# A change to a kernel

A Trainium2 kernel in raw Bass. Each change is traced through the code before it is run; then its result is given, and at the end why.

## The inputs

From the reference program:

~~~python
D_MODEL = 1024
BATCH = 1
SEQ = 256
DEPTH = 1
GRID_W = 64
CTX_LEN = 256
N_MIXERS = 2
A_HEADS = 4
A_DK = 128
A_DV = 256
N_DIR = 2
CHUNK = 64
D_FF = 2816
EPS = 1e-6
A_PROJ = 2 * A_HEADS * A_DK + A_HEADS * A_DV + D_MODEL + 2 * N_DIR * A_HEADS
N_A = sum(1 for i in range(DEPTH) if i % N_MIXERS == 0)
N_B = DEPTH - N_A
DEPTH_2 = 2
N_A_LAYERS = DEPTH_2 // 2
N_B_LAYERS = DEPTH_2 - N_A_LAYERS
N_SUBLAYERS = 3
GLA_HEADS = 4
GLA_DK = D_MODEL // 2 // GLA_HEADS
GLA_DV = D_MODEL // GLA_HEADS
GLA_GATE_RANK = 16
GLA_TAU = 16.0
GLA_CHUNK = 64
MLA_HEADS = 8
QK_NOPE = 128
QK_ROPE = 64
V_HEAD = 128
KV_LORA = 256
Q_LORA = 384
ROPE_THETA = 10000.0
Q_BLOCK = 128
MAX_POS_OFFSET = 1024
_drawn_inputs = setup_inputs
def setup_inputs(seed=0):
    out = dict(first_inputs(seed))
    for name, value in second_inputs(seed + 1).items():
        if name != "x":
            out[name + "_2"] = value
    return out
def setup_inputs(seed=0):
    import zlib
    import numpy as np
    out = dict(_drawn_inputs(seed))
    spreads = {}
    factors = {'g_ffn': 3.145,
     'a_head_gain': 5.197,
     'f_b_conv': 8.0,
     'kv_cond_b_2': 8.0,
     'mla_g_q_2': 3.983}
    for name, (base, spread) in spreads.items():
        noise = np.random.default_rng([zlib.crc32(name.encode()), seed]).standard_normal(out[name].shape)
        drawn = base * np.exp(spread * noise) if base else spread * noise
        out[name] = __import__('jax').numpy.asarray(drawn.astype(out[name].dtype))
    for name, factor in factors.items():
        out[name] = (out[name] * factor).astype(out[name].dtype)
    return out
~~~

## The kernel

This version passes the check below. Parts that the changes do not touch are left out, as marked.

~~~python
import concourse.bass as bass
from concourse import mybir
from contextlib import ExitStack
import numpy as np
D, SEQ, FF = 1024, 256, 2816
P = 128
DT = D // P
FT = FF // P
HEADS, DK, DV, CHUNK = 4, 128, 256, 64
MLA_HEADS, ROPE, Q_LORA = 8, 64, 384
EPS = 1e-6
TILES = 16
CW = TILES * P
# ... lines 14 to 19 left out
N_CHUNKS = C_FFN[-1] + FFN_CHUNKS
EARLY = [C_FFN[1], C_GLA, C_FFN[2], C_FFN[3], C_FFN[4]]
NORMAL = [c for c in range(N_CHUNKS) if c not in EARLY and c - 1 not in EARLY]
STREAM = list(range(N_CHUNKS))
# ... lines 24 to 28 left out
FIRST_MODS = 16
N_UNITS = N_MOD - FIRST_MODS
COND_UNITS = M_COND[0] - FIRST_MODS
RAW_SLOTS, HI_SLOTS = 5, 4
# ... lines 33 to 56 left out
def build(nc, w_stream, m_stream, w_gup, xT, ctxT, c_cols, c_row, c2_row, cols_d, const_d,
          pos_d, out_d):
    f32, f32r, i32 = mybir.dt.float32, mybir.dt.float32r, mybir.dt.int32
    ALU, ACT, AX = mybir.AluOpType, mybir.ActivationFunctionType, mybir.AxisListType
    LN_EXP = "natural_log_exp_and_others"
    ctx = ExitStack()
    with ctx:
# ... lines 64 to 66 left out
        def sem(name):
            if name not in sems:
                sems[name] = ctx.enter_context(nc.semaphore(name))
            return sems[name]
        raw = sb("raw", [P, RAW_SLOTS, CW])
# ... lines 72 to 75 left out
        X = sb("X", [P, 2, D])
        hh = sb("hh", [P, DT, 2, SEQ], f32r)
        hhi, hlo = hh[:, :, 0], hh[:, :, 1]
# ... lines 79 to 108 left out
        mrow = at("mrow", 4, [4, FIRST_MODS * P])
        hid_hi = at("hid_hi", 8, [P, FT, SEQ], f32r)
        hid_lo = at("hid_lo", 8 + FT, [P, FT, SEQ], f32r)
        XF = at("XF", 36, [P, DT, SEQ])
# ... lines 113 to 155 left out
        SQF = at("SQF", 52, [P, DT, SEQ])
# ... lines 157 to 167 left out
        banks = ctx.enter_context(nc.psum_tensor("bank", [P, 8, 512], f32))
        bank = [banks[:, b] for b in range(8)]
# ... lines 170 to 176 left out
        ident, ones = cst("ident"), cst("ones")
        cb2, crow = cst("sel"), cst("madd")
        s_raw = [sem(f"raw_loaded{j}") for j in range(RAW_SLOTS)]
        s_hi, s_lo, s_pe = sem("chunk_rounded"), sem("chunk_rest"), sem("chunk_used")
# ... lines 181 to 184 left out
        def w_hi(c, a, b):
            if c in EARLY or c - 1 in EARLY:
                return whx[:, int(c not in EARLY), a:b]
            return whi[:, hi_slot(c), a:b]
        def hi_free(c):
            if c in EARLY or c - 1 in EARLY:
                n = EARLY.index(c if c in EARLY else c - 1)
                return ((s_pe, C_FFN[0] + FT + 8), (s_pe, C_FFN[1] + FT + 8), (s_st, 3 * HEADS),
                        (s_pe, C_FFN[2] + FT + 8), (s_pv, MLA_HEADS))[n]
            n = NORMAL.index(c) - HI_SLOTS
            return (s_pe, NORMAL[n] + 1) if n >= 0 else None
        def w_lo(c, a, b):
            return wlo[:, c % RAW_SLOTS, a:b]
        units, units_ahead = [0], {}
        THIRD = COND_UNITS + 2
        def unit_slot(u):
            return u % 2 if u < THIRD else (2, 0, 1)[(u - THIRD) % 3]
        def unit_ahead(u):
            return next((v for v in range(u - 1, -1, -1) if unit_slot(v) == unit_slot(u)),
                        COND_UNITS - 1 if u == THIRD else None)
        def unit_loads(u):
# ... lines 206 to 211 stand in the diff
            act.wait_ge(s_raw[c % RAW_SLOTS], 16 * (c // RAW_SLOTS + 1))
            if hi_free(c):
                act.wait_ge(*hi_free(c))
            nc.scalar.activation(w_hi(c, 0, CW), raw[:, c % RAW_SLOTS], ACT.Copy).then_inc(s_hi, 1)
        def dve_split(dve, c):
            if c >= N_CHUNKS:
                return
            units_ahead[c] = units[0]
            dve.wait_ge(s_hi, c + 1)
            nc.vector.tensor_tensor(w_lo(c, 0, CW), raw[:, c % RAW_SLOTS], w_hi(c, 0, CW).bitcast(f32),
                                    ALU.subtract).then_inc(s_lo, 1)
        def mm(out, lhsT, rhs, start):
            return nc.tensor.matmul(out, lhsT, rhs, start=start, stop=True, skip_group_check=True)
        def mm3(out, c, s, rhi, rlo, start):
            wh, wl = w_hi(c, s * P, (s + 1) * P), w_lo(c, s * P, (s + 1) * P)
            mm(out, wh, rhi, start)
            mm(out, wh, rlo, False)
            return mm(out, wl, rhi, False)
        def mm3w(out, c, w, hi, lo, start):
            wh, wl = w_hi(c, w, w + 512), w_lo(c, w, w + 512)
            mm(out, hi, wh, start)
            mm(out, hi, wl, False)
            return mm(out, lo, wh, False)
        def mm3p(out, c, k, hi, lo, start):
            out = out.rearrange("p (c m n) -> p c m n", c=2, m=2)
            wh, wl = [w.rearrange("p c (m k n) -> p c m k n", m=2, k=DT)[:, :, :, k]
                      for w in (whx if c in EARLY else whi[:, hi_slot(c):hi_slot(c) + 2], wlo[:, c % RAW_SLOTS:c % RAW_SLOTS + 2])]
            mm(out, hi, wh, start)
            mm(out, hi, wl, False)
            return mm(out, lo, wh, False)
        def mm2(out, c, s, both, start):
            mm(out, w_hi(c, s * P, (s + 1) * P), both.rearrange("p a n -> p (a n)"), start)
            return mm(out[:, 0:SEQ], w_lo(c, s * P, (s + 1) * P), both[:, 0], False)
        s_h = sem("input_tile_split")
        s_hhi = sem("input_tile_rounded")
        def pe_pair(pe, c, bk, hi=hhi, lo=hlo, last=True, wait=None, between=None):
            pe.wait_ge(s_lo, c + 1)
            for m in range(2):
                if m and between:
                    between()
                for k in range(DT):
                    if m == 0 and wait is not None:
                        pe.wait_ge(s_h, wait + k + 1)
# ... lines 255 to 269 stand in the diff
                for g in range(4):
                    k = k0 + g
                    ins = mm3w(o, c, g * 512, his[n](k), los[n](k), k == 0)
            ins.then_inc(s_pe, 1)
        s_yb = sem("out_group_ready")
        GROUPS = [(t, h) for t in range(2) for h in range(2)]
        def out_bank(t, h):
            return bank[2 * t + h][:]
# ... lines 278 to 282 left out
        def pe_out_chunk(pe, c, k0, hi, lo, first, fourth=None):
            for g in range(2):
                for t, h in GROUPS:
                    if fourth is not None and (t, h, g) == (1, 1, 0):
                        pe.wait_ge(*fourth)
                    ins = mm3w(out_bank(t, h), c, g * D + h * 512, tok(hi, k0 + g, t), tok(lo, k0 + g, t),
# ... lines 289 to 293 left out
        def pe_out_last(pe, c0, k0, hi, lo, order=TAIL, first=lambda: None, second=lambda: None, mid=None):
            for i, n in order:
                t, h = GROUPS[i]
# ... lines 297 to 300 left out
                for g in range(2):
# ... lines 302 to 304 left out
                    ins = mm3w(out_bank(t, h), c0 + n, g * D + h * 512, tok(hi, k, t), tok(lo, k, t), False)
# ... lines 306 to 309 left out
        def pe_out_long(pe, c0, k0, hi, lo, ready=lambda n: None, pre=lambda half: None):
            for i, n in LONG_TAIL:
                t, h = GROUPS[i]
                if (i, n) == (0, n):
                    pe.wait_ge(s_lo, c0 + n + 1)
# ... lines 315 to 317 left out
                for g in range(2):
                    k = k0 + 2 * n + g
                    ins = mm3w(out_bank(t, h), c0 + n, g * D + h * 512, tok(hi, k, t), tok(lo, k, t), False)
# ... lines 321 to 325 left out
        s_sq, s_stat, s_rstd, s_ln = sem("squares"), sem("mean_square"), sem("rstd"), sem("log_mean_square")
        NORMS = [8, 8] + [2] * 4 + [2] + [3]
        N_X1, N_CTX, N_GHEAD, N_KVL, N_QL = 0, 1, 2, 6, 7
        def sq(n):
            return SQF if n < N_KVL else SQL
        def act_squares(act, n, src, wait=None, table=True):
            if table:
                act.preload_act_table_set(LN_EXP)
            for j in range(NORMS[n]):
                if wait is not None:
                    act.wait_ge(*wait(j))
# ... lines 337 to 342 stand in the diff
                pe.wait_ge(s_ln, n)
            for j in range(NORMS[n]):
                pe.wait_ge(s_sq, before + j + 1)
                ins = mm(bank[7][:, (n % 2) * SEQ:(n % 2 + 1) * SEQ], ones, sq(n)[:, j], j == 0)
            ins.then_inc(s_stat, 1)
        def act_rstd(act, n, dim):
            act.wait_ge(s_stat, n + 1)
            if n:
                act.wait_ge(s_rstd, n)
            nc.scalar.activation(lnt[:], bank[7][:, (n % 2) * SEQ:(n % 2 + 1) * SEQ], ACT.Ln, bias=eps[:, 0:1],
                                 scale=1.0 / dim).then_inc(s_ln, 1)
            act.wait_ge(s_ln, n + 1)
# ... lines 355 to 359 left out
        def link(dve, ins):
            vsteps[0] += 1
            ins.then_inc(s_vstep, 1)
            dve.wait_ge(s_vstep, vsteps[0])
# ... lines 364 to 371 left out
        for _name in ("x1", "ctx", "f0", "f1", "gla", "f2", "f3", "kv", "mla", "f4"):
            MODULATED[_name] = _n
            _n += 8 if _name in ("x1", "ctx") else 4 if _name == "kv" else 11
        def dve_modulate(dve, n, A, sh, stage, src, hi=hhi, lo=hlo):
            u0 = U[stage]
            dve.wait_ge(s_rstd, n + 1)
            for j in range(DT + 1):
                if j < DT:
                    if u0 or j >= 3:
                        dve.wait_ge(s_h, u0 + max(j - 2, 0))
                    nc.vector.scalar_tensor_tensor(out=T[:, j % 3], in0=src[:, j], scalar=A(j), in1=rs(n),
                                                   op0=ALU.mult, op1=ALU.mult).then_inc(s_t, 1)
                if j:
                    k = j - 1
                    dve.wait_ge(s_hhi, u0 + k + 1)
# ... lines 387 to 397 stand in the diff
            _n += 4 if _name == "kv" else 8 if _name in ("x1", "ctx", "lstm_y", "gla_y", "mla_y") else 12
        PIECES = ((0, 2), (2, 4), (4, 6), (6, 8))
        def first_ready(name, k):
            return U[name] + k // 2 + 1
        def second_ready(name, k):
            return U[name] + len(PIECES) + k + 1
# ... lines 404 to 425 left out
        def xrow(t, h):
            return X[:, t, h * 512:(h + 1) * 512]
# ... lines 428 to 434 left out
        def pe_pre(pe, pre, t, halves=(0, 1)):
            for half in halves:
                pe.wait_ge(s_xn, 4 * PRES.index(pre) + 2 * t + half + 1)
                for j in range(4 * half, 4 * half + 4):
# ... lines 439 to 442 left out
                    nc.tensor.transpose(turned(t, j), XN[:, j * P:(j + 1) * P], ident).then_inc(s_tpn, 1)
        def pe_turn_out(pe, t):
            for j in range(DT):
                if j % 4 == 0:
                    pe.wait_ge(s_xu, XU["f4"] + 2 * t + j // 4 + 1)
                nc.tensor.transpose(bank[(6, 4)[t] + j // 4][:, (j % 4) * P:(j % 4 + 1) * P],
                                    X[:, t, j * P:(j + 1) * P], ident).then_inc(s_tpn, 1)
# ... lines 450 to 452 left out
        def dve_half(dve, n):
            dve.wait_ge(s_xsq, OTHERS.index(n) + 1)
            nc.vector.tensor_scalar(uu[:, n:n + 1], ss[:, n, 0:1], 1.0 / D, EPS, ALU.mult, ALU.add).then_inc(s_uu, 1)
# ... lines 456 to 458 left out
        def act_row_rstd(act, n, src, wait, out=False, between=None):
# ... lines 460 to 479 left out
        def act_boundary(act, stage):
            pre = NEXT[stage]
            for t in range(2):
# ... lines 483 to 500 left out
                else:
                    act.wait_ge(s_tpn, turned_from(None) + 8 * t + 8)
                    nc.scalar.activation(OUT[:, 4:8, t * P:(t + 1) * P], four(bank[(7, 5)[t]][:]),
                                         ACT.Copy).then_inc(s_fo, 1)
# ... lines 505 to 511 left out
        def act_scaled(act, name, t, tiles):
            m0, _, q = PRE[name]
            p0 = turned_from("f3" if name == "kv" else name)
            act.wait_ge(s_h, U[name] + (2 if name == "kv" else len(PIECES)) * t)
# ... lines 516 to 521 left out
        def dve_scaled(dve, name, tiles):
            m0, _, q = PRE[name]
            dve.wait_ge(s_tpn, turned_from(name) + bank_turned(0, tiles[-1]))
# ... lines 525 to 528 left out
        def dve_first_piece(dve, name, i):
# ... lines 530 to 535 left out
            nc.vector.tensor_copy(part(hhi), TX[:, a:b]).then_inc(s_hhi, 1)
            dve.wait_ge(s_hhi, U[name] + i + 1)
            nc.vector.tensor_tensor(part(hlo), TX[:, a:b], part(hhi).bitcast(f32), ALU.subtract).then_inc(s_h, 1)
# ... lines 539 to 547 left out
        def dve_kv_piece(dve, t, b):
            t0, u0 = MODULATED["kv"] + 2 * t, U["kv"] + 2 * t
# ... lines 550 to 552 left out
            dve.wait_ge(s_hhi, u0 + b + 1)
            nc.vector.tensor_tensor(part(klo), TX[:, 4 * b:4 * b + 4], part(khi).bitcast(f32),
                                    ALU.subtract).then_inc(s_h, 1)
        def dve_second_tiles(dve, name):
            t0, u0 = MODULATED[name] + 3, U[name] + len(PIECES)
            for j in range(DT + 1):
                if j < DT:
                    dve.wait_ge(s_t, t0 + j + 1)
                    nc.vector.tensor_copy(tok(hhi, j, 1), TX[:, j]).then_inc(s_hhi, 1)
                if j:
                    k = j - 1
                    dve.wait_ge(s_hhi, u0 + k + 1)
                    nc.vector.tensor_tensor(tok(hlo, k, 1), TX[:, k], tok(hhi, k, 1).bitcast(f32),
                                            ALU.subtract).then_inc(s_h, 1)
# ... lines 567 to 580 left out
        def dve_update(dve, stage, t, behind=lambda h: None):
            x0 = XU[stage] + (4 if stage == "f0" else 2) * t
            for h in range(2):
                dve.wait_ge(s_tw, twc[0] - 1 + h)
                if stage in PLAIN:
                    nc.vector.tensor_tensor(xrow(t, h), xrow(t, h), TW[:, h], ALU.add).then_inc(s_xu, 1)
                else:
                    n = rn("post", stage, t)
                    dve.wait_ge(s_rr, n + 1)
                    nc.vector.scalar_tensor_tensor(out=xrow(t, h), in0=TW[:, h], scalar=rr[:, n:n + 1],
                                                   in1=xrow(t, h), op0=ALU.mult, op1=ALU.add).then_inc(s_xu, 1)
# ... lines 592 to 636 left out
        def act_gate_row(act, stage, banks):
# ... lines 638 to 641 left out
            for h in range(2):
                nc.scalar.activation(crow[:, h * 512:(h + 1) * 512], bank[banks[h]][:], ACT.Copy).then_inc(s_crow, 1)
# ... lines 644 to 655 left out
        def dve_mod_bias(dve, a, b):
            dve.wait_ge(s_mused, b - FIRST_MODS)
# ... lines 658 to 662 left out
        def dve_gate_coef(dve, stage):
            if stage in PLAIN:
                a = 16 if stage == "lstm" else 40
                dve.wait_ge(s_mused, a + 8 - FIRST_MODS)
                nc.vector.tensor_tensor(mod[:, a:a + 8], mod[:, a:a + 8], cols[:, a:a + 8], ALU.add).then_inc(s_cgo, 1)
# ... lines 668 to 685 left out
        def mcol(a):
            return lambda j: mod[:, a + j:a + j + 1]
# ... lines 688 to 697 left out
        def pe_ffn(pe, f):
            c0, name = C_FFN[f], f"f{f}"
            pe.wait_ge(s_lo, c0 + 2)
            for t in range(2):
                for k in range(DT):
                    pe.wait_ge(s_h, second_ready(name, k) if t else first_ready(name, k))
# ... lines 704 to 720 left out
            for t in range(2, FT):
                pe.wait_ge(s_lo, c0 + t + 1)
# ... lines 723 to 739 left out
            if f == 3:
                pe.wait_ge(s_h, U["kv"] + 4)
            last = FT // 2 - (2 if f > 2 else 3)
            for d in range(last):
                pe.wait_ge(s_lo, c0 + FT + d + 1)
# ... lines 745 to 752 left out
            if f > 2:
                pe.wait_ge(s_lo, c0 + FT + last + 2)
# ... lines 755 to 768 left out
        def act_ffn(act, f, rows=lambda t: None, after=()):
# ... lines 770 to 772 left out
            nc.scalar.activation(TW[:, 0], bank[4][:], ACT.Copy).then_inc(s_ub, 1)
# ... lines 774 to 778 left out
            nc.scalar.activation(TW[:, 1], bank[5][:], ACT.Copy).then_inc(s_ub, 1)
# ... lines 780 to 787 left out
            for t in range(FT):
# ... lines 789 to 791 left out
                else:
# ... lines 793 to 796 left out
                    nc.scalar.activation(GU[:, t % 2], banks[:, b:b + 2, SEQ:], ACT.Copy).then_inc(s_part, 1)
# ... lines 798 to 811 left out
                nc.scalar.activation(hid_hi[:, t], T[:, t % 3], ACT.Copy).then_inc(s_hidhi, 1)
# ... lines 813 to 832 left out
        def dve_ffn(dve, f, after_up=lambda t: None, after=()):
            c0, after = C_FFN[f], dict(after)
            def rest(t):
                dve.wait_ge(s_hidhi, FT * f + t + 1)
                nc.vector.tensor_tensor(hid_lo[:, t], T[:, t % 3], hid_hi[:, t].bitcast(f32),
                                        ALU.subtract).then_inc(s_hid, 1)
            for t in range(FT):
# ... lines 840 to 846 left out
                else:
                    b, (gate, value) = up_pair(t), (GU[:, t % 2, m] for m in range(2))
                    dve.wait_ge(s_part, ADDS * f + t - 1)
                    nc.vector.tensor_tensor(GU[:, t % 2], GU[:, t % 2], banks[:, b:b + 2, 0:SEQ], ALU.add)\
                        .then_inc(s_add, 1)
                    mods(dve, min(UP_UNITS[f][t], 1))
                if f == 0:
# ... lines 854 to 857 left out
                    nc.vector.scalar_tensor_tensor(out=CG[:, 64:256], in0=gate[:, 0:192], scalar=w[0], in1=CG[:, 64:256],
                                                   op0=ALU.mult, op1=ALU.add).then_inc(s_cstep, 1)
                    dve.wait_ge(s_cstep, 2 * t + 2)
                    nc.vector.scalar_tensor_tensor(out=CG[:, 0:192], in0=gate[:, 64:256], scalar=w[2], in1=CG[:, 0:192],
                                                   op0=ALU.mult, op1=ALU.add).then_inc(s_conv, 1)
                if t:
                    rest(t - 1)
                dve.wait_ge(s_silu, FT * f + t + 1)
                if t == 0:
                    dve.wait_ge(s_h, U["kv"] + 4 if f == 3 else U[f"f{f}"] + 12)
# ... lines 868 to 876 left out
            rest(FT - 1)
            for d in range(FT // 2):
                dve_split(dve, c0 + FT + d + 2)
                mods(dve, DOWN_UNITS[f][d])
                if d in after:
                    after[d]()
        s_in = [sem(f"inputs_loaded{j}") for j in range(8)]
        s_gup, s_c2 = sem("gla_gate_weights_loaded"), sem("second_c_loaded")
# ... lines 885 to 890 stand in the diff
        s_eps = sem("eps_set")
        s_qk, s_vb = sem("qk_bank_read"), sem("v_bank_read")
        s_gr = sem("gates_read")
        s_ga, s_gd = sem("gate_exp_ln"), sem("gate_rows")
        s_uT, s_uc = sem("u_columns"), sem("u_columns_read")
        s_os, s_sg = sem("o_bank_read"), sem("o_sigmoid")
        s_s = sem("qk_scores")
        s_arg, s_e = sem("decay_exponents"), sem("decay_weights")
        s_p, s_num, s_rc = sem("weighted_scores"), sem("head_rows"), sem("denominators_inverted")
        s_y0, s_y1, s_yr = sem("first_direction_scaled"), sem("directions_added"), sem("head_rows_rstd")
        s_yn, s_yt = sem("head_rows_normalised"), sem("head_rows_turned")
        s_y = sem("gated_tile")
        EXPS = 6
        def row_bank(t, d):
# ... lines 905 to 934 stand in the diff
                if a >= 3:
                    pe.wait_ge(s_qk, a - 2)
                pe_pair(pe, c + 3 + j, 4 + a % 3, *(((hhi, hlo), (chi, clo))[n]), n == 1)
            keys(0, 0)
            pe.wait_ge(s_lo, c + 3)
            pe.wait_ge(s_ln, 2)
            for n, hi, lo in ((1, hhi, hlo), (0, chi, clo)):
                for k in range(DT):
                    if n == 0:
                        pe.wait_ge(s_h, U["ctx"] + k + 1)
                    ins = mm3(bank[7][:, n * SEQ:(n + 1) * SEQ], c + 2, k, hi[:, k], lo[:, k], k == 0)
# ... lines 946 to 949 left out
            tiles = [(chi, clo, 0), (chi, clo, 1), (hhi, hlo, 0), (hhi, hlo, 1)]
            his = [lambda k, b=b, t=t: b[:, k, t * P:(t + 1) * P] for b, _, t in tiles]
            los = [lambda k, b=b, t=t: b[:, k, t * P:(t + 1) * P] for _, b, t in tiles]
            def values(j):
                pe_wide(pe, c + 5 + j, 4 * (j % 2), [bank[b + 4 * (j // 2)][:] for b in range(4)], his, los)
            pe.wait_ge(s_xc, 4)
# ... lines 956 to 959 left out
            def rows(h):
                if h:
                    pe.wait_ge(s_e, EXPS * h - 1)
                for d in range(2):
                    q = (d * 4 + h) * P
                    ins = mm(bank[2][:, d * SEQ:(d + 1) * SEQ], cst("sel")[0:36, q:q + P], mt[:], True)
                ins.then_inc(s_bc, 1)
            def scores(h):
                if h:
                    pe.wait_ge(s_p, 2 * h)
                for st in range(4):
                    ins = mm(bank[st // 2][:, (st % 2) * SEQ:(st % 2 + 1) * SEQ], K[:, h, st * P:(st + 1) * P],
# ... lines 972 to 996 left out
            def out_chunk(j):
                pe.wait_ge(s_lo, c + 14 + j)
                pe.wait_ge(s_h, U["lstm_y"] + 2 * j + 2)
                if j < 2:
                    pe_out_chunk(pe, c + 13 + j, 2 * j, hhi, hlo, j == 0, None if j else (s_y, 2 * HEADS - 2))
            pe.wait_ge(s_in[5], 16)
# ... lines 1003 to 1005 left out
            for st in range(4):
                ins = nc.tensor.transpose(bank[1][:, st * 36:(st + 1) * 36], ut[:, st * P:(st + 1) * P],
                                          ident[0:36, 0:36])
            for t in range(2):
                ins = nc.tensor.transpose(bank[1][:, (4 + t) * 36:(5 + t) * 36], th[:, t * P:(t + 1) * P],
                                          ident[0:36, 0:36])
# ... lines 1012 to 1040 left out
            out_chunk(1)
            pe.wait_ge(s_y1, 2 * HEADS)
            pe_gate_row(pe, "lstm", (5, 6))
            pe_out_last(pe, c + 15, 4, hhi, hlo, HEAD_TAIL, lambda: out_chunk(2), lambda: out_chunk(3))
        def act_lstm(act):
            c = C_LSTM
            act.wait_ge(s_in[0], 16)
# ... lines 1048 to 1078 stand in the diff
            def values_read(half):
                act.wait_ge(s_pe, c + 7 + 2 * half)
                for b in (1, 3):
                    nc.scalar.activation(V[:, b, 2 * half:2 * half + 2, 0:DV],
                                         bank[b + 4 * half][:].rearrange("p (h v) -> p h v", h=2), ACT.Copy)\
                        .then_inc(s_vb, 1)
            for j in range(9):
# ... lines 1086 to 1106 left out
            def gate_read(j):
                act.wait_ge(s_pe, c + 9 + j + 1)
                nc.scalar.activation(flat(OS[:, 2 * j:2 * j + 2]), bank[3][:], ACT.Copy).then_inc(s_os, 1)
# ... lines 1110 to 1116 left out
            def rows_rstd(h, t):
                u = 2 * h + t
                act.wait_ge(s_y1, u + 1)
                alink(act, nc.scalar.activation(junk[:, t * DV:(t + 1) * DV], YA[:, t], ACT.Square,
# ... lines 1121 to 1124 left out
            def round_head(h):
                for j in (2 * h, 2 * h + 1):
                    act.wait_ge(s_y, j + 1)
                    nc.scalar.activation(hhi[:, j], T[:, j % 4], ACT.Copy).then_inc(s_hhi, 1)
# ... lines 1129 to 1157 left out
            act.preload_act_table_set(LN_EXP)
# ... lines 1159 to 1175 left out
        def dve_lstm(dve):
            c = C_LSTM
            nc.vector.memset(eps[:], EPS)
            nc.vector.memset(c4[:].bitcast(f32), 0.0).then_inc(s_eps, 1)
            nc.vector.memset(gi[:], 0.0)
            nc.vector.memset(ut[:], 0.0)
            nc.vector.memset(mt[:], 0.0)
            nc.vector.memset(th[:], 0.0)
# ... lines 1184 to 1199 stand in the diff
            nc.vector.tensor_tensor(modc[:], pm[:, 1], cols[:, 0:FIRST_MODS], ALU.add)
# ... lines 1201 to 1206 stand in the diff
            for j in range(2):
                dve.wait_ge(s_pe, c + j + 1)
# ... lines 1209 to 1217 stand in the diff
            link(dve, nc.vector.tensor_scalar(g_all[:], bank[7][:], col("b_gate"), None, ALU.add))
            nc.vector.tensor_copy(gi[0:4], g_all[0:4])
            nc.vector.tensor_copy(two(gi[32:36]), two(g_all[32:36])[:, :, ::-1])
            nc.vector.tensor_copy(gf[0:4], g_all[64:68])
            nc.vector.tensor_copy(two(gf[32:36]), two(g_all[96:100])[:, :, ::-1]).then_inc(s_gr, 1)
            mods(dve, 2)
# ... lines 1224 to 1233 left out
            link(dve, nc.vector.scalar_tensor_tensor(out=gf[:], in0=gf[:], scalar=0.0, in1=ga[:], op0=ALU.min,
                                                     op1=ALU.subtract))
            link(dve, nc.vector.tensor_tensor_scan(g_all[0:36], ones[0:36, 0:1].to_broadcast([36, 512]), gf[:], 0.0,
                                                   ALU.mult, ALU.add))
            link(dve, nc.vector.tensor_tensor(gi[:], gi[:], g_all[0:36], ALU.subtract))
            link(dve, nc.vector.tensor_tensor_scan(gf[:], gi[:], gi[:], 0.0, ALU.max, ALU.max))
            nc.vector.tensor_tensor(ga[:], gf[:], g_all[0:36], ALU.add).then_inc(s_gr, 1)
# ... lines 1241 to 1252 left out
            def values_read(half):
                if half == 0:
                    nc.vector.memset(V[:, :, :, DV:], 1.0)
                dve.wait_ge(s_pe, c + 7 + 2 * half)
                for b in (0, 2):
                    nc.vector.tensor_copy(V[:, b, 2 * half:2 * half + 2, 0:DV],
                                          bank[b + 4 * half][:].rearrange("p (h v) -> p h v", h=2)).then_inc(s_vb, 1)
# ... lines 1260 to 1295 left out
            def directions(h, t):
                u = 2 * h + t
                dve.wait_ge(s_y0, u + 1)
                nc.vector.scalar_tensor_tensor(out=YA[:, t], in0=row_bank(t, 1)[:, 0:DV], scalar=den[:, u, 1:2],
                                               in1=YA[:, t], op0=ALU.mult, op1=ALU.add).then_inc(s_y1, 1)
# ... lines 1301 to 1306 left out
            def gated(h):
                dve.wait_ge(s_yt, h + 1)
                dve.wait_ge(s_sg, 1)
                if h >= 2:
                    dve.wait_ge(s_h, U["lstm_y"] + 2 * h - 2)
# ... lines 1312 to 1315 left out
            def rest_head(h):
                for v in range(2):
                    j = 2 * h + v
                    dve.wait_ge(s_hhi, U["lstm_y"] + j + 1)
                    nc.vector.tensor_tensor(hlo[:, j], T[:, j % 4], hhi[:, j].bitcast(f32), ALU.subtract)\
                        .then_inc(s_h, 1)
            dve.wait_ge(s_in[5], 16)
# ... lines 1323 to 1425 left out
        def pe_gla(pe):
            c = C_GLA
            pe.wait_ge(s_lo, c + 2)
            for t in range(2):
                for k in range(DT):
                    pe.wait_ge(s_h, second_ready("gla", k) if t else first_ready("gla", k))
# ... lines 1432 to 1438 left out
            pe.wait_ge(s_lo, c + 3)
# ... lines 1440 to 1474 left out
            def updates(h):
# ... lines 1476 to 1478 left out
                for n in range(3):
                    half = slice(64 * (n % 2), 64 * (n % 2) + 64)
# ... lines 1481 to 1500 left out
            def out_chunk(j):
                pe.wait_ge(s_lo, c + 14 + j)
                pe.wait_ge(s_h, U["gla_y"] + 2 * j + 2)
# ... lines 1504 to 1530 left out
            pe_out_long(pe, c + 14, 2, hhi, hlo, lambda n: pe.wait_ge(s_h, U["gla_y"] + 2 * n + 4),
                        lambda half: pe_pre(pe, "f2", 0, (half,)))
        flat = lambda x: x.rearrange("p a b -> p (a b)")
        def act_gla(act):
# ... lines 1535 to 1539 left out
            nc.scalar.activation(GV[:, 0, 0:512], bank[4][:], ACT.Copy).then_inc(s_gvb, 1)
            act_split(act, c + 3)
            act.wait_ge(s_pe, c + 2)
            nc.scalar.activation(GV[:, 1, 0:512], bank[5][:], ACT.Copy).then_inc(s_gvb, 1)
# ... lines 1544 to 1562 left out
            def keys_read(h):
# ... lines 1564 to 1566 left out
                nc.scalar.activation(flat(kut[h % 2][:]), bank[1][:, 0:SEQ], ACT.Copy).then_inc(s_kut, 1)
# ... lines 1568 to 1573 left out
            def round_head(h):
                for j in (2 * h, 2 * h + 1):
                    act.wait_ge(s_y, 2 * HEADS + j + 1)
                    nc.scalar.activation(hhi[:, j], T[:, j % 2], ACT.Copy).then_inc(s_hhi, 1)
# ... lines 1578 to 1601 left out
        def dve_gla(dve):
# ... lines 1603 to 1652 left out
            def states(h):
# ... lines 1654 to 1657 left out
                for n in range(1, 3):
                    dve.wait_ge(s_st, 3 * h + n)
                    nc.vector.scalar_tensor_tensor(out=ST[h % 2][:, n], in0=ST[h % 2][:, n - 1],
                                                   scalar=eb4[:, 4 * h + n, CHUNK - 1:CHUNK],
                                                   in1=upd(n), op0=ALU.mult, op1=ALU.add).then_inc(s_st, 1)
            def finish_head(h):
                dve.wait_ge(s_rstd, N_GHEAD + h + 1)
                dve.wait_ge(s_r, 4)
                dve.wait_ge(s_h, U["gla_y"] + 2 * h)
# ... lines 1667 to 1673 left out
                for v in range(2):
                    j = 2 * h + v
                    dve.wait_ge(s_hhi, U["gla_y"] + j + 1)
                    nc.vector.tensor_tensor(hlo[:, j], T[:, v], hhi[:, j].bitcast(f32), ALU.subtract)\
                        .then_inc(s_h, 1)
# ... lines 1679 to 1714 left out
        def act_latent(act, l0, n, hi=lhi):
            for j in range(n):
                act.wait_ge(s_lt, l0 + j + 1)
                nc.scalar.activation(hi[:, j], T[:, j], ACT.Copy).then_inc(s_lhi, 1)
        def dve_latent(dve, l0, n, norm, g, srcs, hi=lhi, lo=llo):
# ... lines 1720 to 1723 left out
            for j in range(n):
                dve.wait_ge(s_lhi, l0 + j + 1)
                nc.vector.tensor_tensor(lo[:, j], T[:, j], hi[:, j].bitcast(f32), ALU.subtract).then_inc(s_l, 1)
# ... lines 1727 to 1770 left out
        def pe_kv(pe):
# ... lines 1772 to 1775 left out
            pe.wait_ge(s_h, U["mla"] + 12)
            pe_pair(pe, DQ, 2)
            pe.wait_ge(s_lo, KEYS + 1)
# ... lines 1779 to 1784 left out
            pe.wait_ge(s_lo, DQ_UQ + 1)
# ... lines 1786 to 1798 left out
        def act_kv(act):
# ... lines 1800 to 1805 left out
            for b in (1, 3):
                nc.scalar.activation(flat(KN[:, 2 * b:2 * b + 2]), bank[KEY_BANKS[b]][:], ACT.Copy).then_inc(s_kn, 1)
# ... lines 1808 to 1812 left out
            for t, half, b in VALUE_BANKS[1::2]:
                nc.scalar.activation(VM[:, t, half * 512:(half + 1) * 512], bank[b][:], ACT.Copy).then_inc(s_vm, 1)
        def dve_kv(dve):
# ... lines 1816 to 1836 left out
            for t, half, b in VALUE_BANKS[0::2]:
                nc.vector.tensor_copy(VM[:, t, half * 512:(half + 1) * 512], bank[b][:]).then_inc(s_vm, 1)
        def mla_out(h):
            return halves(QUERY_BANKS[h % 4])[h // 4]
        def pe_mla(pe):
# ... lines 1842 to 1845 left out
            for j, s0, count in ((DQ_UQ, 8, 2), (UQ1, 0, 5), (UQ2, 0, 5)):
                pe.wait_ge(s_lo, j + 1)
# ... lines 1848 to 1877 left out
            def values(h):
                pe.wait_ge(s_ptr, h + 1)
                pe.wait_ge(s_qn, h % 4 + 1)
                if h >= 4:
                    pe.wait_ge(s_h, U["mla_y"] + h - 3)
# ... lines 1883 to 1885 left out
                mm(o[:, P:], v(1), PT[:, h % 2, 2 * P:], False).then_inc(s_pv, 1)
# ... lines 1887 to 1899 left out
            pe.wait_ge(s_lo, c + 1)
            for g in range(2):
                for t, half in GROUPS[2:] + GROUPS[:2]:
                    if g == 0 and (t, half) != (1, 1):
                        pe.wait_ge(s_h, U["mla_y"] + (7 + half if t == 0 else 6))
# ... lines 1905 to 1907 left out
        def act_mla(act):
            c = C_MLA_OUT
            act_split(act, UQ2)
            for b in range(4):
# ... lines 1912 to 1914 left out
                nc.scalar.activation(flat(QN[:, 2 * b:2 * b + 2]), bank[QUERY_BANKS[b]][:], ACT.Copy).then_inc(s_qn, 1)
            def round_head(h):
                act.wait_ge(s_pv, h + 1)
                nc.scalar.activation(hhi[:, h], mla_out(h), ACT.Copy).then_inc(s_hhi, 1)
# ... lines 1919 to 1926 left out
            for h in range(MLA_HEADS):
# ... lines 1928 to 1932 left out
                nc.scalar.activation(PT[:, h % 2], bank[6][:, 0:3 * P], ACT.Copy).then_inc(s_ptr, 1)
# ... lines 1934 to 1942 left out
        def dve_mla(dve):
# ... lines 1944 to 1949 left out
            def softmax(h):
# ... lines 1951 to 1954 left out
                nc.vector.scalar_tensor_tensor(out=s, in0=bank[(5, 4)[h % 2]][:, 0:3 * P], scalar=(P + ROPE) ** -0.5,
                                               in1=cst("amask"), op0=ALU.mult, op1=ALU.add).then_inc(s_scr, 1)
# ... lines 1957 to 1962 left out
            def rest_head(h):
                dve.wait_ge(s_hhi, U["mla_y"] + h + 1)
                nc.vector.tensor_tensor(hlo[:, h], mla_out(h), hhi[:, h].bitcast(f32), ALU.subtract).then_inc(s_h, 1)
# ... lines 1966 to 2031 left out
        def _(sp):
            sp.dma_start(ccol[:], c_cols).then_inc(s_in[0], 16)
            unit = [0]
            def rows(n):
                for u in range(unit[0], min(n, N_UNITS)):
                    if unit_ahead(u) is not None:
                        sp.wait_ge(s_mused, unit_ahead(u) + 1)
                    sp.dma_start(unit_row(u), m_stream[u]).then_inc(s_mod[unit_slot(u)], 16)
                    unit[0] = u + 1
            def chunks(a, b):
# ... lines 2042 to 2048 stand in the diff
                    rows(ahead + (3 if ahead >= COND_UNITS else 2))
# ... lines 2050 to 2058 stand in the diff
            chunks(12, N_CHUNKS)
            rows(N_UNITS)
            for t in range(2):
                for b in range(2):
                    sp.wait_ge(s_fo, 2 * t + 2)
                    sp.dma_start(out_d[:, 4 * b:4 * b + 4, t * P:(t + 1) * P],
                                 OUT[:, 4 * b:4 * b + 4, t * P:(t + 1) * P]).then_inc(s_out, 16)
            sp.wait_ge(s_out, 64)
        @block.gpsimd
        def _(pool):
            pool.wait_ge(s_lo, C_LSTM + 1)
            pool.dma_start(cb[:], c_row.partition_broadcast(P)).then_inc(s_in[4], 16)
# ... lines 2071 to 2078 left out
def _by_output(w):
    return _tiles(w).reshape(P, -1, CW).transpose(1, 0, 2)
def _by_input(w):
    return _tiles(w).transpose(0, 2, 1, 3).reshape(P, -1, CW).transpose(1, 0, 2)
def _wide(w):
    k, m = w.shape
    return w.reshape(k // P, P, m // 512, 512).transpose(1, 2, 0, 3).reshape(P, -1, CW).transpose(1, 0, 2)
def _up_pairs(w):
    k = w.shape[0]
    t = _tiles(w).reshape(P, 2, FT, k // P, P)
    return t.transpose(0, 2, 1, 3, 4).reshape(P, FT, CW).transpose(1, 0, 2)
# ... lines 2090 to 2120 left out
def kernel(**inputs):
# ... lines 2122 to 2157 left out
    w_stream = np.ascontiguousarray(np.concatenate(stream, axis=0))
# ... lines 2159 to 2187 left out
~~~

## The check

Each version is built for the chip and then run in the instruction-level simulator with its race detector on. The run must end, and the outputs must be finite and agree with the reference within bounds. A version can fail by a data race, a semaphore race, a deadlock, NaN or inf, wrong values, a read of memory that it has not written, or a refusal by the build. The simulator fills memory that was never written with NaN and refuses most reads of bytes that still belong to an earlier tile.

## Change 1, to the kernel above

~~~diff
--- before.py
+++ after.py
@@ -206,6 +206,27 @@
             return sum(unit_slot(v) == unit_slot(u) for v in range(u + 1))
         def unit_row(u):
             return cb[:] if unit_slot(u) == 2 else mring[:, unit_slot(u)]
+        HALF = CW // 2
+        s_rawh = {c: sem(f"raw_half_loaded{c}") for c in (0, DT - 1)}
+        s_hih, s_loh = sem("chunk_half_rounded"), sem("chunk_half_rest")
+        def act_first_half(act, c):
+            if c in s_rawh:
+                act.wait_ge(s_rawh[c], 16)
+            else:
+                act.wait_ge(s_raw[c % RAW_SLOTS], 16 * (c // RAW_SLOTS + 1))
+            if hi_free(c):
+                act.wait_ge(*hi_free(c))
+            nc.scalar.activation(w_hi(c, 0, HALF), raw[:, c % RAW_SLOTS, 0:HALF], ACT.Copy).then_inc(s_hih, 1)
+        def act_second_half(act, c):
+            act.wait_ge(s_raw[c % RAW_SLOTS], 16 * (c // RAW_SLOTS + 1))
+            nc.scalar.activation(w_hi(c, HALF, CW), raw[:, c % RAW_SLOTS, HALF:], ACT.Copy).then_inc(s_hi, 1)
+        def dve_halves(dve, c):
+            units_ahead[c] = units[0]
+            for half, (rounded, rest) in enumerate(((s_hih, s_loh), (s_hi, s_lo))):
+                a = half * HALF
+                dve.wait_ge(rounded, c + 1)
+                nc.vector.tensor_tensor(w_lo(c, a, a + HALF), raw[:, c % RAW_SLOTS, a:a + HALF],
+                                        w_hi(c, a, a + HALF).bitcast(f32), ALU.subtract).then_inc(rest, 1)
         def act_split(act, c):
             if c >= N_CHUNKS:
                 return
@@ -255,15 +276,28 @@
                     ins = mm3(bank[bk][:, m * SEQ:(m + 1) * SEQ], c, m * DT + k, hi[:, k], lo[:, k], k == 0)
             if last:
                 ins.then_inc(s_pe, 1)
-        def pe_first_chunks(pe, u0, parts):
-            for k in range(DT):
-                pe.wait_ge(s_h, u0 + k + 1)
-                for c, b, tiles in parts:
-                    for m in range(tiles):
-                        ins = mm3(b[:, m * SEQ:(m + 1) * SEQ], c, m * DT + k, hhi[:, k], hlo[:, k],
-                                  k == 0 and m == 0)
-                    if k == DT - 1:
-                        ins.then_inc(s_pe, 1)
+        def pe_first_chunks(pe, u0, c):
+            def high(k, n):
+                for m in range(2):
+                    w = w_hi(c + n, (m * DT + k) * P, (m * DT + k + 1) * P)
+                    mm(bank[4 + n][:, m * SEQ:(m + 1) * SEQ], w, hhi[:, k], k == 0 and m == 0)
+                    mm(bank[4 + n][:, m * SEQ:(m + 1) * SEQ], w, hlo[:, k], False)
+            pe.wait_ge(s_hi, c + 1)
+            for k in range(DT + 2):
+                if k < DT:
+                    pe.wait_ge(s_h, u0 + k + 1)
+                    high(k, 0)
+                if k == 2:
+                    pe.wait_ge(s_hi, c + 2)
+                if k >= 2:
+                    high(k - 2, 1)
+            for n in range(2):
+                pe.wait_ge(s_lo, c + n + 1)
+                for k in range(DT):
+                    for m in range(2):
+                        ins = mm(bank[4 + n][:, m * SEQ:(m + 1) * SEQ],
+                                 w_lo(c + n, (m * DT + k) * P, (m * DT + k + 1) * P), hhi[:, k], False)
+                ins.then_inc(s_pe, 1)
         def pe_wide(pe, c, k0, outs, his, los):
             pe.wait_ge(s_lo, c + 1)
             for n, o in enumerate(outs):
@@ -337,6 +371,22 @@
                 if n and j == 0:
                     act.wait_ge(s_stat, n)
                 nc.scalar.activation(sq(n)[:, j], src(j), ACT.Square).then_inc(s_sq, 1)
+        s_pair = sem("squares_paired")
+        def act_first_squares(act):
+            act.wait_ge(s_in[3], 16)
+            for j in range(0, DT, 4):
+                nc.scalar.activation(SQF[:, j:j + 4], XF[:, j:j + 4], ACT.Square).then_inc(s_sq, 4)
+        def dve_first_pairs(dve):
+            for j in (0, 4):
+                dve.wait_ge(s_sq, j + 4)
+                ins = nc.vector.tensor_tensor(SQF[:, j:j + 2], SQF[:, j:j + 2], SQF[:, j + 2:j + 4], ALU.add)
+            link(dve, ins)
+            nc.vector.tensor_tensor(SQF[:, 0:2], SQF[:, 0:2], SQF[:, 4:6], ALU.add).then_inc(s_pair, 1)
+        def pe_first_stat(pe):
+            pe.wait_ge(s_pair, 1)
+            for j in range(2):
+                ins = mm(bank[7][:, 0:SEQ], ones, SQF[:, j], j == 0)
+            ins.then_inc(s_stat, 1)
         def pe_stat(pe, n):
             before = sum(NORMS[:n])
             if n:
@@ -387,11 +437,12 @@
                     nc.vector.scalar_tensor_tensor(out=lo[:, k], in0=T[:, k % 3], scalar=sh(k),
                                                    in1=hi[:, k].bitcast(f32), op0=ALU.add,
                                                    op1=ALU.subtract).then_inc(s_h, 1)
-        def act_modulate(act, sh, stage, hi=hhi):
+        def act_modulate(act, sh, stage, hi=hhi, between=lambda j: None):
             t0 = MODULATED[stage]
             for j in range(DT):
                 act.wait_ge(s_t, t0 + j + 1)
                 nc.scalar.activation(hi[:, j], T[:, j % 3], ACT.Identity, bias=sh(j)).then_inc(s_hhi, 1)
+                between(j)
         U, _n = {}, 0
         for _name in ("x1", "ctx", "lstm_y", "f0", "f1", "gla", "gla_y", "f2", "f3", "kv", "mla", "mla_y", "f4"):
             U[_name] = _n
@@ -885,6 +936,7 @@
         s_out = sem("output_stored")
         s_bc = sem("decay_rows_broadcast")
         s_scol, s_c4h, s_c4 = sem("c_silu"), sem("c_rounded"), sem("c_split")
+        s_mg, s_mrow2 = sem("first_mods_group"), sem("last_mods_rows")
         s_mrow, s_mT, s_mm0 = sem("first_mods_rows"), sem("first_mods_columns"), sem("first_mods_read")
         s_xt, s_xc = sem("x_tokens_transposed"), sem("x_tokens_copied")
         s_cb = sem("c_rows_silu")
@@ -905,30 +957,41 @@
             return bank[4 + 2 * t + d]
         def turned_bank(h):
             return bank[3 if h < HEADS - 1 else 4]
+        X_BANKS = (4, 5, 6, 0)
         def pe_lstm(pe):
             c = C_LSTM
+            def turn_x(n):
+                t, h = GROUPS[n]
+                for j in range(4):
+                    ins = nc.tensor.transpose(bank[X_BANKS[n]][:, j * P:(j + 1) * P],
+                                              XF[:, 4 * h + j, t * P:(t + 1) * P], ident)
+                ins.then_inc(s_xt, 1)
             pe.wait_ge(s_c4, 1)
             for k in range(DT):
                 if k == 4:
                     pe.wait_ge(s_in[6], 16)
-                    pe_stat(pe, N_X1)
-                pe.wait_ge(s_lo, k + 1)
+                    pe.wait_ge(s_in[3], 16)
+                    for n in range(3):
+                        turn_x(n)
+                    pe_first_stat(pe)
                 for g in range(4):
+                    if g % 2 == 0:
+                        pe.wait_ge((s_loh, s_lo)[g // 2], k + 1)
                     mm(bank[g][:], c4[:, k], w_hi(k, g * 512, (g + 1) * 512), k == 0)
                     ins = mm(bank[g][:], c4[:, k], w_lo(k, g * 512, (g + 1) * 512), False)
+                    if k == DT - 1 and g < 3:
+                        ins.then_inc(s_mg, 1)
                 ins.then_inc(s_pe, 1)
-            pe.wait_ge(s_mrow, 4)
-            for m in range(FIRST_MODS):
-                ins = nc.tensor.transpose(bank[4][:, 4 * m:4 * m + 4], mrow[:, m * P:(m + 1) * P], ident[0:4, 0:4])
+            for g in range(4):
+                pe.wait_ge((s_mrow, s_mrow2)[g // 2], g % 2 + 1)
+                for m in range(4 * g, 4 * g + 4):
+                    ins = nc.tensor.transpose(bank[7][:, SEQ + 4 * m:SEQ + 4 * m + 4], mrow[:, m * P:(m + 1) * P],
+                                              ident[0:4, 0:4])
             ins.then_inc(s_mT, 1)
-            for t in range(2):
-                for j in range(DT):
-                    ins = nc.tensor.transpose(out_bank(t, j // 4)[:, (j % 4) * P:(j % 4 + 1) * P],
-                                              XF[:, j, t * P:(t + 1) * P], ident)
-            ins.then_inc(s_xt, 1)
+            turn_x(3)
+            pe.wait_ge(s_xc, 3)
+            pe_first_chunks(pe, U["x1"], c)
             pe.wait_ge(s_mm0, 1)
-            pe.wait_ge(s_lo, c + 2)
-            pe_first_chunks(pe, U["x1"], [(c, bank[4], 2), (c + 1, bank[5], 2)])
             pe_stat(pe, N_CTX)
             def keys(j, n):
                 a = 2 + 2 * j + n
@@ -1048,31 +1111,37 @@
             nc.scalar.activation(scol[:], ccol[:], ACT.Silu).then_inc(s_scol, 1)
             act.wait_ge(s_scol, 1)
             act.wait_ge(s_eps, 1)
+            act.preload_act_table_set(LN_EXP)
             for n in range(2):
                 nc.scalar.activation(c4[:, :, 2 * n:2 * n + 1], scol[:, :, n:n + 1], ACT.Copy).then_inc(s_c4h, 1)
+            def halves_of(j):
+                act_first_half(act, j)
+                act_second_half(act, j)
+            def x_tokens(n):
+                act.wait_ge(s_xt, n + 1)
+                t, h = GROUPS[n]
+                nc.scalar.activation(xrow(t, h), bank[X_BANKS[n]][:], ACT.Copy).then_inc(s_xc, 1)
             for j in range(4):
-                act_split(act, j)
-            act_squares(act, N_X1, lambda j: XF[:, j], lambda j: (s_in[3], 16), False)
-            act_split(act, 4)
-            act_split(act, 5)
-            act_split(act, 6)
-            act_split(act, 7)
-            act_split(act, c)
-            act_split(act, c + 1)
-            act.wait_ge(s_pe, 8)
-            for g in range(2):
-                nc.scalar.activation(mrow[:, g * 512:(g + 1) * 512], bank[g][0:4], ACT.Copy).then_inc(s_mrow, 1)
-            act.preload_act_table_set(LN_EXP)
+                halves_of(j)
+            act_first_squares(act)
+            x_tokens(0)
+            halves_of(4)
+            x_tokens(1)
+            for j in range(5, 8):
+                halves_of(j)
             act_rstd(act, N_X1, D)
-            act_modulate(act, mcol(0), "x1")
+            act_first_half(act, c)
+            for g in (2, 3):
+                act.wait_ge(*((s_mg, 3) if g == 2 else (s_pe, DT)))
+                nc.scalar.activation(mrow[:, g * 512:(g + 1) * 512], bank[g][0:4], ACT.Copy).then_inc(s_mrow2, 1)
+            act_second_half(act, c)
+            act_modulate(act, mcol(0), "x1", between=lambda j: act_split(act, c + 1) if j == 0 else None)
             act_split(act, c + 2)
             act_squares(act, N_CTX, lambda j: XC[:, j], lambda j: (s_in[2], 16), False)
             act_split(act, c + 3)
             act_rstd(act, N_CTX, D)
             act_modulate(act, lambda j: modc[:, j:j + 1], "ctx", chi)
-            act.wait_ge(s_xt, 1)
-            for t in range(2):
-                nc.scalar.activation(xrow(t, 1), out_bank(t, 1), ACT.Copy).then_inc(s_xc, 1)
+            x_tokens(3)
             act.wait_ge(s_in[4], 16)
             nc.scalar.activation(cb[:], cb[:], ACT.Silu).then_inc(s_cb, 1)
             act.preload_act_table_set(LN_EXP)
@@ -1184,16 +1253,19 @@
             dve.wait_ge(s_c4h, 2)
             nc.vector.tensor_tensor(c4[:, :, 1:4:2], scol[:], c4[:, :, 0:4:2].bitcast(f32), ALU.subtract)\
                 .then_inc(s_c4, 1)
-            for j in range(c + 1):
-                dve_split(dve, j)
-            dve.wait_ge(s_pe, 8)
-            for g in range(2, 4):
+            for j in range(DT):
+                dve_halves(dve, j)
+                if j == 3:
+                    dve_first_pairs(dve)
+                    dve.wait_ge(s_xt, 3)
+                    nc.vector.tensor_copy(xrow(1, 0), bank[X_BANKS[2]][:]).then_inc(s_xc, 1)
+            for g in range(2):
+                dve.wait_ge(s_mg, g + 1)
                 nc.vector.tensor_copy(mrow[:, g * 512:(g + 1) * 512], bank[g][0:4]).then_inc(s_mrow, 1)
-            dve_split(dve, c + 1)
             dve.wait_ge(s_in[1], 16)
             dve.wait_ge(s_mT, 1)
             nc.vector.tensor_reduce(CG[:, 0:2 * FIRST_MODS],
-                                    bank[4][:, 0:4 * FIRST_MODS].rearrange("p (m t) -> p m t", t=2), AX.X, ALU.add)\
+                                    bank[7][:, SEQ:SEQ + 4 * FIRST_MODS].rearrange("p (m t) -> p m t", t=2), AX.X, ALU.add)\
                 .then_inc(s_mm0, 1)
             dve.wait_ge(s_mm0, 1)
             pm = CG[:, 0:2 * FIRST_MODS].rearrange("p (m t) -> p t m", t=2)
@@ -1201,6 +1273,8 @@
             link(dve, nc.vector.tensor_tensor(mod[:, 0:FIRST_MODS], pm[:, 0], cols[:, 0:FIRST_MODS], ALU.add))
             dve_coef_pre(dve, 1, 8, col("g_mix", 0, 8))
             dve_modulate(dve, N_X1, cq(1), mcol(0), "x1", XF)
+            dve_split(dve, c)
+            dve_split(dve, c + 1)
             dve_coef_pre(dve, 0, 8, col("g_mix", 0, 8), modc)
             dve_split(dve, c + 2)
             dve_split(dve, c + 3)
@@ -1209,9 +1283,6 @@
                 nc.vector.tensor_copy(flat(Q[:, 2 * j:2 * j + 2]), bank[4 + j][:]).then_inc(s_qk, 1)
             dve_modulate(dve, N_CTX, cq(0), lambda j: modc[:, j:j + 1], "ctx", XC, chi, clo)
             nc.vector.memset(gf[:], 0.0)
-            dve.wait_ge(s_xt, 1)
-            for t in range(2):
-                nc.vector.tensor_copy(xrow(t, 0), out_bank(t, 0)).then_inc(s_xc, 1)
             two = lambda x: x.rearrange("p (a b) -> p a b", a=2)
             dve_split(dve, c + 4)
             dve.wait_ge(s_pe, c + 3)
@@ -2042,7 +2113,12 @@
                 for c in range(a, b):
                     if c >= RAW_SLOTS:
                         sp.wait_ge(s_pe, c - RAW_SLOTS + 1)
-                    sp.dma_start(raw[:, c % RAW_SLOTS], w_stream[STREAM[c]]).then_inc(s_raw[c % RAW_SLOTS], 16)
+                    a = 0
+                    if c in s_rawh:
+                        a = HALF
+                        sp.dma_start(raw[:, c % RAW_SLOTS, 0:a], w_stream[STREAM[c], :, 0:a]).then_inc(s_rawh[c], 16)
+                    sp.dma_start(raw[:, c % RAW_SLOTS, a:], w_stream[STREAM[c], :, a:])\
+                        .then_inc(s_raw[c % RAW_SLOTS], 16)
                     if c in EARLY and c != C_GLA and c != C_FFN[2]:
                         continue
                     ahead = units_ahead[c - 2] if c > DT + 3 else -2
@@ -2050,9 +2126,9 @@
             chunks(0, 4)
             sp.dma_start(XF[:], xT).then_inc(s_in[3], 16)
             sp.dma_start(con[:, 0:2 * P], const_d[:, 0:2 * P]).then_inc(s_in[6], 16)
-            chunks(4, 6)
+            chunks(4, 8)
             sp.dma_start(cols[:], cols_d).then_inc(s_in[1], 16)
-            chunks(6, 10)
+            chunks(8, 10)
             sp.dma_start(XC[:], ctxT).then_inc(s_in[2], 16)
             chunks(10, 12)
             sp.dma_start(con[:, 2 * P:], const_d[:, 2 * P:]).then_inc(s_in[5], 16)
~~~

### Trace

1. The hunks, in order.
- Chunk helpers: `act_first_half`, `act_second_half`, `dve_halves`; semaphores `s_rawh` (chunks 0 and 7), `s_hih`, `s_loh`; buffers `raw`, `whi`, `wlo`.
- `pe_first_chunks`: high products first, low products later; banks 4 and 5, `s_hi`, `s_lo`, `s_pe`.
- First squares: two ACT squares with `then_inc(s_sq, 4)`, DVE pair sums, `s_pair`, and a two-matmul statistic in bank 7 columns 0:256.
- `act_modulate` gains `between`.
- New `s_mg`, `s_mrow2`.
- `pe_lstm`: x transposes into banks 4, 5, 6, 0; mod transposes move from bank 4 to bank 7 columns 256:320.
- `act_lstm`: new order, earlier table preload, `x_tokens`.
- `dve_lstm`: halves, pairs, bank 6 copy, `mrow` groups 0 and 1, the reduce from bank 7, later splits of `c` and `c + 1`.
- SP: two DMAs for chunks 0 and 7; `cols` moves behind chunk 7.

2. Can a half be read before its load? Chunk 0 puts columns 0:1024 on `s_rawh[0]` and the rest on `s_raw[0]`. The first half waits `s_rawh[c]`, 16, and the second waits `s_raw`, 16. Chunk 7 uses slot 2: its second half waits for 16*(7//5+1)=32, which is chunk 2's 16 plus its own 16. Both DMAs follow `sp.wait_ge(s_pe, 3)`. Rebinding `a` does no harm, since `range(a, b)` is already built. Closed.

3. Do the half counters line up? For chunks 0 to 7, `s_hih` and `s_hi` each rise by one. PE at k waits `s_loh` k+1 before g=0 and `s_lo` k+1 before g=2. Columns 0:1024 are g=0,1. Chunk 8 raises `s_hih` to 9 with no waiter at 9; `dve_split(c)` waits `s_hi` 9, and the first half is earlier on ACT, whose queue the Trainium skill's PSUM page calls strict FIFO. Reuse of `whi` at chunk 4 waits `s_pe` 1, and at chunk 8 `s_pe` 5. `wlo` reuse follows the DMA that waited for PE. Closed.

4. Squares. ACT squares tiles 0:4 and 4:8, taking `s_sq` to 4 and 8. DVE waits 4 then 8, adds 2:4 into 0:2 and 6:8 into 4:6, links on the second add, then adds 4:6 into 0:2. PE sums two tiles, so all eight are counted. `before` for the ctx norm stays 8. The ctx squares reuse SQF after `s_stat` 1. An increment of 4 on a compute instruction is unusual: the Trainium skill's overview says compute semaphores step by 1. Whether the builder rejects it cannot be read from the printed lines; it remains a small risk.

5. Can the new orders deadlock? ACT: halves 0–3, squares, `x_tokens(0)` waiting `s_xt` 1. PE reaches `turn_x(0)` after k=3, needing `s_lo` 4, which DVE gives after ACT's halves of chunk 3. XF and `con` are queued before chunk 4. PE's statistic waits `s_pair`, which DVE raises before waiting `s_xt` 3, and PE has passed the three turns by then. Then ACT halves 4–7, `act_rstd`, the first half of chunk 8 (`s_pe` 5), `s_mg` 3, `s_pe` 8. PE needs only `s_lo` 8 for that. `cols` follows chunk 7, whose wait is `s_pe` 3. No cycle.

6. `pe_first_chunks`. `s_xc` 3 needs ACT's two copies and DVE's one; the fourth increment, `x_tokens(3)`, comes after `act_modulate` x1, which depends on DVE's later `s_t`. So banks 4, 5 and 6 are read by then. Start is set at k=0, m=0 only; m=1 finds cleared bits and overwrites. The trips for n=0 are k=0..7, for n=1 k-2=0..7. Chunk 9 is rounded after modulate tile 0, so `s_hi` 10 at k=2 arrives. Low products wait `s_lo` 9 and 10; `s_pe` becomes 9 and then 10, matching DVE's Q reads. Closed.

7. Bank 0 for `turn_x(3)`: DVE's `mrow` copy of bank 0 raised `s_mrow`, and PE waited for it. The printed `pe.wait_ge(s_xc, 4)` guards the value products. Groups 2 and 3 of `mrow` wait `s_mg` 3 and `s_pe` 8. Closed.

8. Bank 7. The statistic is in columns 0:256, and ACT reads it in `act_rstd`: `nc.scalar.activation(lnt[:], bank[7][:, (n % 2) * SEQ:...], ACT.Ln, ...).then_inc(s_ln, 1)`. PE then writes `bank[7][:, SEQ + 4 * m:SEQ + 4 * m + 4]`. Is that Ln read ordered before the first transposes? For g=0 PE waits `s_mrow` 1. DVE raises it after `dve_halves(7)` and `s_mg` 1. `dve_halves(7)` waits `s_hih` 8 and `s_hi` 8, both from ACT's halves of chunk 7. On ACT the Ln comes after those halves. PE's own earlier waits are `s_loh` 8 and `s_lo` 8, with the same origin. Neither DVE nor PE waits `s_ln` or `s_rstd` before m=0..7.

9. Groups g=2 and 3 wait `s_mrow2`, raised by ACT behind the Ln, so transposes m=8..15 are ordered. Transposes m=0..7 are not. Columns differ, but the bank and all four quadrants are the same. The Trainium skill's PSUM page says a TensorE write and a ScalarE read of one bank and quadrant collide even at disjoint columns, and that PSUM must be guarded by bank. The code elsewhere does so: `pe_stat` waits `s_ln` n before using the other half of bank 7, and `values(h)` waits for the reads of the other half of its bank. Before the change, these transposes went to bank 4.

10. Would timing hide it? After the second half of chunk 7, ACT can start the Ln at once, while DVE still has a 1024-column subtract and PE has groups 2 and 3. The Ln would normally finish first. That is a delay and not an order; a detector working from waits would still report the pair, while one that looks only at actual overlap may not.

11. Two further bank 7 uses: DVE's reduce waits `s_mT`, which follows `s_mrow2` and so the Ln. `pe_stat(N_CTX)` follows `s_mm0` and `s_ln` 1. Closed.

12. Forecast: the counts, values and progress hold. The fault met first is the unordered PE write of transposes m=0..7 into bank 7 against ACT's Ln read of that bank. The increment of 4 ranks below it. A data race on a PSUM bank is the likely report, with some chance that the timing lets it through.

Verdict before the run: it fails with a data race (chance of passing: 36 in 100).

### Result

The version failed with a data race.

~~~text
PsumBankConflict: PSUM bank conflict (core 0): PE WRITE(bank) and the earlier Activation READ(bank) both use PSUM bank 7, partitions 0-31, and nothing orders them: the earlier instruction is Activation instruction #24 and engine PE is only synchronized with Activation instructions through #23.
Prior Instruction I-8164 : ACT Activation wait:S[mean_square]>=1 out=[dt.float32@lnt_set:[[256, 128], [1, 256]]] in=[dt.float32@bank_set+3584:[[4096, 128], [1, 256]], dt.float32@eps_set:[[1, 128], [1, 1]], 0.0009765625, 0] func=ActivationFunctionType.Ln  update:S[log_mean_square]++1
Current Instruction I-215 :  PE Matmult wait:S[first_mods_rows]>=1 out=[dt.float32@bank_set+3840:[[4096, 128], [1, 4]]] in=[dt.float32@con_set:[[3200, 4], [1, 4]], dt.float32@mrow_51_set:[[2048, 4], [1, 128]]] start_tensor_calc=True stop_tensor_calc=True is_transpose=True tile_size=(32, 128) tile_position=(0, 0) 
~~~

## Why change 1 failed

Another version passed the same check. Against the failing version:

~~~diff
--- before.py
+++ after.py
@@ -982,6 +982,7 @@
                     if k == DT - 1 and g < 3:
                         ins.then_inc(s_mg, 1)
                 ins.then_inc(s_pe, 1)
+            pe.wait_ge(s_ln, 1)
             for g in range(4):
                 pe.wait_ge((s_mrow, s_mrow2)[g // 2], g % 2 + 1)
                 for m in range(4 * g, 4 * g + 4):
~~~

The message names PE instruction I-215, a transpose with `wait:S[first_mods_rows]>=1`, writing bank 7 at `bank_set+3840`, against the Ln activation I-8164 reading the same bank at `bank_set+3584`. The offsets count fp32 elements: 3584 is bank 7's column 0 (7*512), where the read of columns 0:256 starts, and 3840 is its column 256. The 4096-element partition step confirms elements.

So the columns are disjoint, the bank is shared. The change moved these transposes from `bank[4]` to `bank[7][:, SEQ + 4 * m:...]`. The first group waits only `s_mrow` 1, raised by DVE, which depends on ACT through the halves of chunk 7. `act_rstd(act, N_X1, D)` follows those halves, so its read is unordered: PE knows Activation through #23, the Ln is #24.

The repair's `pe.wait_ge(s_ln, 1)` cures it, since the Ln itself raises `s_ln` on completion. The deciding rule is the PSUM page's, to guard by bank and quadrant, and the message enforces it. By that page an actual overlap on a chip raises PSUM_COLLISION and can corrupt the read; whether these two overlap in time is not run.

The trace in hindsight. Steps 8 and 9 decided it: "Neither DVE nor PE waits `s_ln` or `s_rstd` before m=0..7", and the pair is the one the message names. Step 10 left open that a detector "that looks only at actual overlap may not" report it; the message settles that, since it speaks of what PE is synchronized with. Step 4's doubt over `then_inc(s_sq, 4)` is settled for build and simulator by the passing version, which keeps it. Step 7 leans on left-out lines for the value products, whose calls are not printed.

To carry over. When a PE write is moved into another half of a PSUM bank, check that it waits, directly or through other engines' waits, on the completion of every other engine's earlier access to that bank and quadrant, disjoint columns included.
